# Hybrid differential-attention and state-space block, gated FFN, final norm

A Trainium2 kernel in Tile, and a series of changes to it. Each change is traced through the code, then its result is given.

The kernel streams 253 weight chunks of 2048 columns through three `raw` slots, splits each into a rounded part and a remainder, all but the first of them in `w_split`, and multiplies them on the tensor engine against activations split the same way. `step` loads chunks up to two ahead, splits one ahead, runs one chunk's matmuls into `psp` tiles, evicts the result and then drains queued attention and state-space tasks. Four attention pairs and four state-space groups fill `mixt`; the output projection of it is added to `x1`, the FFN fills `hhl`, and the down projection adds to `x1` before the final norm. SBUF pools are opened and closed by phase, with `mixp` and `pb` on the right side and the others on the left. Generated semaphores order the conflicting reads and writes of a tile, except between two tensor engine instructions, which get queue order only, and a slot is reused only after all accesses of its former tile.

## The inputs

The reference program's inputs, by name, type and shape:

~~~text
x: float32 [1, 256, 2048]
norm_mix_w: float32 [1, 2048]
w_in: float32 [1, 2048, 11296]
lambda_q1: float32 [1, 128]
lambda_k1: float32 [1, 128]
lambda_q2: float32 [1, 128]
lambda_k2: float32 [1, 128]
subln_w: float32 [1, 256]
conv_w: float32 [1, 4, 3072]
conv_b: float32 [1, 3072]
dt_bias: float32 [1, 32]
a_log: float32 [1, 32]
d_skip: float32 [1, 32]
ssm_norm_w: float32 [1, 2048]
w_out: float32 [1, 4096, 2048]
norm_ffn_w: float32 [1, 2048]
w_gate: float32 [1, 2048, 5632]
w_up: float32 [1, 2048, 5632]
w_down: float32 [1, 5632, 2048]
norm_final_w: float32 [2048]
~~~

## The kernel

This version passes the check below.

~~~python
import math
from contextlib import ExitStack
import numpy as np
import concourse.bass as bass
import concourse.tile as tile
from concourse import mybir
from concourse._compat import with_exitstack
F32 = mybir.dt.float32
F32R = mybir.dt.float32r
AF = mybir.ActivationFunctionType
ALU = mybir.AluOpType
AX = mybir.AxisListType
PSUM = bass.MemoryType.PSUM
P = 128
D = 2048
T = 256
KT = D // P
AH = 8
SH = 32
SG = 4
NCONV = 24
DFF = 5632
NF = DFF // 512
MIX_ORDER = (4, 5, 6, 0, 1, 2, 7, 3)
LAM0 = 0.8 - 0.6 * math.exp(-0.3 * 0)
QSC = 128.0 ** -0.5
MASKED = -1e37
C_MIX, C_FFN, C_CW, C_CB, C_LAM = 0, 16, 32, 128, 152
NCOLS = 156
R_DTB, R_ALOG, R_DSK, R_SUB, R_SSM, R_FIN = 0, 32, 64, 96, 352, 2400
NROWS = 4448
K_ID, K_U, K_G, K_ND = 0, 128, 256, 384
NCST = 640
@with_exitstack
def block_kernel(ctx: ExitStack, tc: tile.TileContext, wst, xT, xtm, cols, rows, cst, out):
    nc = tc.nc
    V, A, G, PE = nc.vector, nc.scalar, nc.gpsimd, nc.tensor
    base = ctx.enter_context(tc.tile_pool(name="base", bufs=1))
    psp = ctx.enter_context(tc.tile_pool(name="psp", bufs=4, space=PSUM))
    def pst():
        return psp.tile([P, 512], F32, tag="ps", name="ps")
    def pmm():
        return psp.tile([P, 512], F32, tag="mm", name="pm")
    def pad(pool, n):
        pool.tile([P, n], F32, name="pad")
    def f32(ap):
        return ap.bitcast(F32)
    def mul(o, a, b):
        V.tensor_tensor(o, a, b, op=ALU.mult)
    def add(o, a, b):
        V.tensor_tensor(o, a, b, op=ALU.add)
    def stt(o, a, s, b, op0, op1):
        V.scalar_tensor_tensor(out=o, in0=a, scalar=s, in1=b, op0=op0, op1=op1)
    def bc_in(ap, n):
        return ap.unsqueeze(2).to_broadcast([ap.shape[0], ap.shape[1], n])
    def bc_out(ap, n):
        return ap.unsqueeze(1).to_broadcast([ap.shape[0], n, ap.shape[1]])
    colt = base.tile([P, NCOLS], F32, name="colt")
    cs = base.tile([P, NCST], F32, name="cs")
    rowt = base.tile([P, R_SSM], F32, name="rowt")
    nhalf = base.tile([P, 2], F32, name="nhalf")
    ones = base.tile([P, P], F32, name="ones")
    A.dma_start(colt, cols)
    G.memset(nhalf, -0.5)
    G.memset(ones, 1.0)
    ident = cs[:, K_ID:K_ID + P]
    U = cs[:, K_U:K_U + P]
    nd = cs[:, K_ND:K_ND + 2 * P]
    def rsqrt(o, ssq, n, eps):
        w = ssq.shape[1]
        G.tensor_scalar(out=o, in0=ssq, scalar1=1.0 / n, scalar2=eps, op0=ALU.mult, op1=ALU.add)
        G.tensor_tensor(out=o, in0=o, in1=nhalf[:, 0:w], op=ALU.pow)
    NCHUNK = wst.shape[0]
    raws, parts, loaded, ready = {}, {}, set(), set()
    def w_dma(i, pieces=1):
        if i >= NCHUNK or i in loaded:
            return
        loaded.add(i)
        raw = base.tile([P, 2048], F32, tag="raw", name="raw", bufs=3)
        raws[i] = raw
        n = 2048 // pieces
        for j in range(pieces):
            nc.sync.dma_start(raw[:, j * n:(j + 1) * n], wst[i, :, j * n:(j + 1) * n])
    def w_split(i):
        if i >= NCHUNK or i in ready:
            return
        ready.add(i)
        raw = raws.pop(i)
        got = []
        for hf in range(2):
            r = raw[:, hf * 1024:(hf + 1) * 1024]
            hi = base.tile([P, 1024], F32R, tag="whi", name="whi", bufs=4)
            lo = base.tile([P, 1024], F32R, tag="wlo", name="wlo", bufs=4)
            A.copy(hi, r)
            V.tensor_tensor(lo, r, f32(hi), op=ALU.subtract)
            got.append((hi, lo))
        parts[i] = got
    class Side:
        def __init__(self):
            self.tasks, self.ran = [], -1
        def later(self, cost, fn, wait=0):
            self.tasks.append((cost, fn, Stream.i + wait if wait else None))
        def drain(self, budget):
            while self.tasks and budget > 0:
                cost, fn, came = self.tasks[0]
                if came is not None and (Stream.i < came or Stream.i == self.ran):
                    break
                self.tasks.pop(0)
                fn()
                self.ran = Stream.i
                budget -= cost
            return budget
    ssd, att = Side(), Side()
    def drain(budget):
        ssd.drain(att.drain(budget))
    def drain_all(q):
        while q.tasks:
            q.ran = -1
            q.tasks = [(c, fn, None) for c, fn, _ in q.tasks]
            q.drain(1e9)
    class Stream:
        i = 0
    def step(mm, budget, post=None):
        i = Stream.i
        w_dma(i)
        w_dma(i + 1)
        w_dma(i + 2)
        w_split(i)
        w_split(i + 1)
        mm(parts.pop(i))
        if post is not None:
            post()
        drain(budget)
        Stream.i += 1
    def mm_feat(pm, hl):
        def run(got):
            for hf in range(2):
                hi, lo = got[hf]
                for k in range(8):
                    kk = hf * 8 + k
                    c = slice(k * P, (k + 1) * P)
                    PE.matmul(pm, hi[:, c], hl[:, kk, :], start=(kk == 0), stop=False)
                    PE.matmul(pm[:, 0:T], lo[:, c], hl[:, kk, 0:T], start=False, stop=(kk == KT - 1))
        return run
    def mm_tok(pms, hl, k0, first, last, toks=(0, 1)):
        def run(got):
            for hf in range(2):
                hi, lo = got[hf]
                for t in toks:
                    for k in range(2):
                        kk = k0 + hf * 2 + k
                        w = slice(k * 512, (k + 1) * 512)
                        xh = hl[:, kk, t * P:(t + 1) * P]
                        xl = hl[:, kk, T + t * P:T + (t + 1) * P]
                        s = first and hf == 0 and k == 0
                        e = last and hf == 1 and k == 1
                        PE.matmul(pms[t], xh, hi[:, w], start=s, stop=False)
                        PE.matmul(pms[t], xh, lo[:, w], start=False, stop=False)
                        PE.matmul(pms[t], xl, hi[:, w], start=False, stop=e)
        return run
    xhl = base.tile([P, KT, 2 * T], F32R, tag="xhl", name="xhl")
    dramp = ctx.enter_context(tc.tile_pool(name="dramp", bufs=1, space=bass.MemoryType.DRAM))
    phase_mix, phase_a, phase_att = ExitStack(), ExitStack(), ExitStack()
    mixp = phase_mix.enter_context(tc.tile_pool(name="mixp", bufs=1, side="right"))
    mixt = mixp.tile([P, 32, T], F32, name="mixt")
    pt = phase_att.enter_context(tc.tile_pool(name="pt", bufs=1))
    pa = phase_a.enter_context(tc.tile_pool(name="pa", bufs=1))
    A.copy(nhalf[:, 1:2], nhalf[:, 0:1])
    warm = psp.tile([P, 512], F32, tag="ps", name="warm")
    for _ in range(9):
        PE.matmul(warm[:, 0:P], ones, ones, start=True, stop=True)
    loaded.add(0)
    raws[0] = base.tile([P, 2048], F32, tag="raw", name="raw", bufs=3)
    xrs = []
    for qd in range(4):
        xr = pt.tile([P, 4, T], F32, tag="v", name="xr", bufs=2)
        xrs.append(xr)
        if qd == 0:
            for k in range(4):
                nc.sync.dma_start(xr[:, k, :], xT[:, k, :])
                nc.sync.dma_start(raws[0][:, k * 512:(k + 1) * 512], wst[0, :, k * 512:(k + 1) * 512])
        else:
            nc.sync.dma_start(xr, xT[:, qd * 4:(qd + 1) * 4, :])
            w_dma(qd, 2)
    nc.sync.dma_start(cs, cst)
    nc.sync.dma_start(rowt, rows[:, 0:R_SSM].to_broadcast([P, R_SSM]))
    def x_split(k):
        xr = xrs[k // 4][:, k % 4, :]
        w = colt[:, C_MIX + k:C_MIX + k + 1]
        A.activation(xhl[:, k, 0:T], xr, AF.Copy, scale=w)
        stt(xhl[:, k, T:2 * T], xr, w, f32(xhl[:, k, 0:T]), ALU.mult, ALU.subtract)
    pm0 = [pmm() for _ in range(4)]
    for qd in range(4):
        got = []
        for j in range(4):
            k = qd * 4 + j
            x_split(k)
            if qd == 0:
                r = raws[0][:, j * 512:(j + 1) * 512]
                hi = base.tile([P, 1024], F32R, tag="whi", name="whi", bufs=4)
                lo = base.tile([P, 1024], F32R, tag="wlo", name="wlo", bufs=4)
                A.copy(hi[:, 0:512], r)
                V.tensor_tensor(lo[:, 0:512], r, f32(hi[:, 0:512]), op=ALU.subtract)
                got.append((hi, lo, 0))
        if qd == 0:
            raws.pop(0)
        else:
            w_split(qd)
            for hi, lo in parts.pop(qd):
                got += [(hi, lo, 0), (hi, lo, 512)]
        for j in range(4):
            k = qd * 4 + j
            hi, lo, o = got[j]
            for c in range(4):
                w = slice(o + c * P, o + (c + 1) * P)
                PE.matmul(pm0[c], hi[:, w], xhl[:, k, :], start=(k == 0), stop=False)
                PE.matmul(pm0[c][:, 0:T], lo[:, w], xhl[:, k, 0:T], start=False, stop=(k == KT - 1))
    Stream.i = 4
    w_dma(4)
    w_dma(5)
    ssq = pt.tile([P, 2, 2], F32, name="ssq")
    def sum_squares():
        for t in range(2):
            for j in range(2):
                xr = pt.tile([P, 1024], F32, tag="v", name="xs", bufs=2)
                nc.sync.dma_start(xr, xtm[t, :, j * 1024:(j + 1) * 1024])
                A.activation(xr, xr, AF.Square, accum_out=ssq[:, t, j:j + 1])
    rstd = pt.tile([P, 2], F32, name="rstd")
    rs0 = pt.tile([P, 2], F32, name="rs0")
    rbc = pt.tile([P, T], F32, name="rbc")
    rbq = pt.tile([P, T], F32, name="rbq")
    def diag_tokens(pool, r, tag="dg", n=P):
        dgs = [pool.tile([P, n], F32, tag=tag, name="dg", bufs=2)[:, 0:P] for _ in range(2)]
        for t in range(2):
            V.tensor_scalar_mul(dgs[t], ident, r[:, t:t + 1])
        return dgs
    def bcast_tokens(dgs, o):
        ps = pst()
        for t in range(2):
            PE.matmul(ps[:, t * P:(t + 1) * P], ones, dgs[t], start=True, stop=True)
        A.copy(o, ps[:, 0:T])
    nlam = pt.tile([P, 1], F32, name="nlam")
    lp = pt.tile([P, 2], F32, name="lp")
    le = pt.tile([P, 2], F32, name="le")
    sub08 = pt.tile([P, T], F32, name="sub08")
    def make_rstd():
        add(rs0, ssq[:, :, 0], ssq[:, :, 1])
        rsqrt(rstd, rs0, D, 1e-6)
        return diag_tokens(pt, rstd)
    def make_scales(dgs):
        bcast_tokens(dgs, rbc)
        V.tensor_scalar_mul(rbq, rbc, QSC)
        mul(lp, colt[:, C_LAM:C_LAM + 2], colt[:, C_LAM + 2:C_LAM + 4])
        ps = pst()
        PE.matmul(ps[:, 0:2], ones, lp, start=True, stop=True)
        A.activation(le, ps[:, 0:2], AF.Exp)
        V.tensor_sub(nlam, le[:, 1:2], le[:, 0:1])
        V.tensor_scalar_add(nlam, nlam, -LAM0)
        V.tensor_scalar_mul(sub08, rowt[:, R_SUB:R_SUB + T], 1.0 - LAM0)
    def evict_sum(pool, pm, o):
        r = pool.tile([P, T], F32, tag="evr", name="evr", bufs=2)
        A.copy(r, pm[:, T:2 * T])
        add(o, pm[:, 0:T], r)
    def evict_feat(pool, pm, o, scale):
        evict_sum(pool, pm, o)
        mul(o, o, scale)
    dt = pa.tile([P, 2, SH], F32, name="dt")
    adt = pa.tile([P, 2, SH], F32, name="adt")
    acs = pa.tile([P, 2, SH], F32, name="acs")
    acd = dramp.tile([SH, T], F32, name="acd")
    dec0 = pa.tile([P, SH], F32, name="dec0")
    ea1 = pa.tile([P, SH], F32, name="ea1")
    def flat(ap):
        return ap.rearrange("p a b -> p (a b)")
    def make_dt(pm):
        dr = pa.tile([P, T], F32, tag="up", name="dr", bufs=2)
        evict_feat(pt, pm, dr, rbc)
        ps = pst()
        for t in range(2):
            PE.transpose(ps[:, t * SH:(t + 1) * SH], dr[0:SH, t * P:(t + 1) * P], ident[0:SH, 0:SH])
        s = [pa.tile([P, 2, SH], F32, tag=f"dts{j}", name=f"dts{j}") for j in range(4)]
        v, e, t2, pl = s
        for t in range(2):
            add(v[:, t, :], ps[:, t * SH:(t + 1) * SH], rowt[:, R_DTB:R_DTB + SH])
        stt(e, v, -1.0, v, ALU.mult, ALU.min)
        A.activation(e, e, AF.Exp)
        V.tensor_scalar_add(t2, e, 2.0)
        V.reciprocal(t2, t2)
        mul(e, e, t2)
        mul(t2, e, e)
        V.tensor_scalar_mul(pl, t2, 1.0 / 15.0)
        for c in (13, 11, 9, 7, 5, 3):
            stt(pl, pl, 1.0 / c, t2, ALU.add, ALU.mult)
        stt(pl, pl, 1.0, e, ALU.add, ALU.mult)
        V.tensor_scalar_max(v, v, 0.0)
        stt(dt, pl, 2.0, v, ALU.mult, ALU.add)
        ae = pa.tile([P, SH], F32, name="ae")
        A.activation(ae, rowt[:, R_ALOG:R_ALOG + SH], AF.Exp)
        stt(adt, dt, -1.0, bc_out(ae, 2), ALU.mult, ALU.mult)
        ps = pst()
        PE.matmul(ps[:, 0:SH], cs[:, K_G:K_G + P], adt[:, 0, :], start=True, stop=True)
        for c in range(2):
            PE.matmul(ps[:, (c + 1) * SH:(c + 2) * SH], U, adt[:, c, :], start=True, stop=True)
        A.activation(dec0, ps[:, 0:SH], AF.Exp)
        A.activation(ea1, ps[:, 2 * SH:3 * SH], AF.Exp)
        V.tensor_copy(flat(acs), ps[:, SH:3 * SH])
        ps = pst()
        for c in range(2):
            PE.transpose(ps[0:SH, c * P:(c + 1) * P], acs[:, c, :], ident)
        act = pa.tile([SH, T], F32, name="act")
        A.copy(act, ps[0:SH, 0:T])
        nc.sync.dma_start(acd, act)
    def conv(pm, j, o):
        up = pa.tile([P, T + 3], F32, tag="up", name="up", bufs=2)
        G.memset(up[:, 0:3], 0.0)
        evict_feat(pt, pm, up[:, 3:T + 3], rbc)
        acc = pa.tile([P, T], F32, tag="acc", name="acc", bufs=2)
        cw = lambda s: colt[:, C_CW + s * NCONV + j:C_CW + s * NCONV + j + 1]
        A.activation(acc, up[:, 0:T], AF.Identity, scale=cw(0), bias=colt[:, C_CB + j:C_CB + j + 1])
        for s in range(1, 4):
            stt(acc, up[:, s:s + T], cw(s), acc, ALU.mult, ALU.add)
        A.activation(o, acc, AF.Silu)
    def ssm_group(g):
        h0 = g * 8
        Bf = pa.tile([P, T], F32, tag="Bf", name="Bf", bufs=2)
        Cf = pa.tile([P, T], F32, tag="Cf", name="Cf", bufs=2)
        Bt = pa.tile([P, P], F32, tag="Bt", name="Bt", bufs=2)
        y = pa.tile([P, 2, 512], F32, tag="y", name="y", bufs=1)
        X = pa.tile([P, 2, 512], F32, tag="X", name="X", bufs=1)
        cbm = pa.tile([P, 2, P], F32, tag="cbm", name="cbm", bufs=1)
        st = pa.tile([P, 512], F32, tag="st", name="st", bufs=1)
        pxs = {}
        def q8(ap):
            return ap.rearrange("p (h q) -> p h q", q=64)
        def bt():
            ps = pst()
            PE.transpose(ps[:, 0:P], Bf[:, 0:P], ident)
            V.tensor_copy(Bt, ps[:, 0:P])
        def cb():
            ps = pst()
            for c in range(2):
                s = slice(c * P, (c + 1) * P)
                PE.matmul(ps[:, s], Bf[:, s], Cf[:, s], start=True, stop=True)
            mul(cbm, ps[:, 0:T].rearrange("p (c l) -> p c l", c=2), bc_out(U, 2))
        def xs_block(b, sil):
            for c in range(2):
                if b == 0:
                    pxs[c] = pst()
                PE.transpose(pxs[c][:, b * P:(b + 1) * P], sil[:, c * P:(c + 1) * P], ident)
        def xs_done():
            for c in range(2):
                mul(q8(X[:, c, :]), q8(pxs[c]), bc_in(dt[:, c, h0:h0 + 8], 64))
                mul(q8(y[:, c, :]), q8(pxs[c]), bc_in(rowt[:, R_DSK + h0:R_DSK + h0 + 8], 64))
        def state():
            Xd = pa.tile([P, 512], F32, tag="Xd", name="Xd", bufs=1)
            mul(q8(Xd), q8(X[:, 0, :]), bc_in(dec0[:, h0:h0 + 8], 64))
            ps = pst()
            PE.matmul(ps, Bt, Xd, start=True, stop=True)
            A.copy(st, ps)
        ys = {}
        def diag(c, hh):
            keep = {}
            def run():
                L = pa.tile([P, 4, P], F32, tag="L", name="L", bufs=2)
                for r in range(4):
                    h = hh * 4 + r
                    V.tensor_scalar(out=L[:, r, :], in0=acr[0][:, h, c * P:(c + 1) * P],
                                    scalar1=acs[:, c, h0 + h:h0 + h + 1], scalar2=0.0,
                                    op0=ALU.subtract, op1=ALU.min)
                A.activation(flat(L), flat(L), AF.Exp)
                mul(L, L, bc_out(cbm[:, c, :], 4))
                keep[0] = L
            def run2():
                if hh == 0:
                    ys[c] = pst()
                for r in range(4):
                    w = slice((hh * 4 + r) * 64, (hh * 4 + r + 1) * 64)
                    PE.matmul(ys[c][:, w], keep[0][:, r, :], X[:, c, w], start=True, stop=True)
            return run, run2
        def y_done(c):
            def run():
                add(y[:, c, :], ys[c], y[:, c, :])
                if c == 1:
                    ps = pst()
                    PE.matmul(ps, Cf[:, P:T], st, start=True, stop=True)
                    yo = pa.tile([P, 512], F32, tag="Xd", name="yo", bufs=1)
                    mul(q8(yo), q8(ps), bc_in(ea1[:, h0:h0 + 8], 64))
                    add(y[:, c, :], y[:, c, :], yo)
            return run
        def gate(t, pz):
            s = pa.tile([P, 512], F32, tag="sz", name="sz", bufs=2)
            A.activation(s, pz, AF.Silu, scale=rstd[:, t:t + 1])
            def run():
                mul(s, y[:, t, :], s)
                q = pa.tile([P, 2], F32, tag="zq", name="zq", bufs=2)
                jk = pst()
                A.activation(jk, s, AF.Square, accum_out=q[:, 0:1])
                rsqrt(q[:, 1:2], q[:, 0:1], 512, 1e-5)
                stt(s, s, q[:, 1:2], wz[0], ALU.mult, ALU.mult)
            def run2():
                ps = pst()
                for b in range(4):
                    PE.transpose(ps[:, b * P:(b + 1) * P], s[:, b * P:(b + 1) * P], ident)
                A.copy(mixt[:, 16 + 4 * g:20 + 4 * g, t * P:(t + 1) * P], ps.rearrange("p (b t) -> p b t", b=4))
            return run, run2
        wz, acr = [], []
        def rows_in():
            wz.append(pa.tile([P, 512], F32, tag="wz", name="wz", bufs=1))
            nc.sync.dma_start(wz[0], rows[:, R_SSM + g * 512:R_SSM + (g + 1) * 512].to_broadcast([P, 512]))
            acr.append(pa.tile([P, 8, T], F32, tag="acr", name="acr", bufs=1))
            row = acd[h0:h0 + 8, :].rearrange("h t -> (h t)").unsqueeze(0).to_broadcast([P, 8 * T])
            nc.sync.dma_start(acr[0], row.rearrange("p (h t) -> p h t", h=8))
        def run_group(budget):
            ssd.later(0, rows_in)
            for what in range(6):
                pm = pmm()
                if what == 0:
                    post = lambda pm=pm: (conv(pm, 16 + g, Bf), ssd.later(0.3, bt, 2))
                elif what == 1:
                    post = lambda pm=pm: (conv(pm, 20 + g, Cf), ssd.later(0.4, cb, 2))
                else:
                    b = what - 2
                    def post(pm=pm, b=b):
                        sil = pa.tile([P, T], F32, tag="sil", name="sil", bufs=3)
                        conv(pm, 4 * g + b, sil)
                        ssd.later(0.1, lambda: xs_block(b, sil), 2)
                step(mm_feat(pm, xhl), budget, post)
            ssd.later(2.4, xs_done, True)
            ssd.later(0.7, state, True)
            tasks = [diag(c, hh) for c in range(2) for hh in range(2)]
            for j in range(4):
                ssd.later(1.4, tasks[j][0], j == 0)
                if j > 0:
                    ssd.later(0.1, tasks[j - 1][1], True)
                if j == 2:
                    ssd.later(0.6, y_done(0), True)
            ssd.later(0.1, tasks[3][1], True)
            ssd.later(1.8, y_done(1), True)
            pz = [pmm(), pmm()]
            for kq in range(4):
                post = None
                if kq == 3:
                    def post():
                        two = [gate(t, pz[t]) for t in range(2)]
                        for part in range(2):
                            for t in range(2):
                                ssd.later(1.3 - 1.2 * part, two[t][part], t == 0)
                step(mm_tok(pz, xhl, kq * 4, kq == 0, kq == 3), budget, post)
        return run_group
    def attention_pair(pr, budget, before_v=None):
        qk = {}
        vh = pt.tile([P, 2, 512], F32R, tag="v", name="vh", bufs=2)
        vl = pt.tile([P, 2, 512], F32R, tag="v", name="vl", bufs=2)
        def head(hh):
            h = 2 * pr + hh
            slope = 2.0 ** -(h + 1)
            def scores(qb):
                st = {}
                def run1():
                    nk = P * (qb + 1)
                    ps = pst()
                    for c in range(2):
                        PE.matmul(ps[:, c * nk:(c + 1) * nk], qk[hh, 0, c][:, qb * P:(qb + 1) * P],
                                  qk[hh, 1, c][:, 0:nk], start=True, stop=True)
                    sc = pt.tile([P, 2, T], F32, tag="sc", name="sc", bufs=2)
                    stt(sc[:, :, 0:nk], bc_out(nd[:, T - nk:T], 2), slope,
                        ps[:, 0:2 * nk].rearrange("p (c k) -> p c k", c=2), ALU.mult, ALU.add)
                    sm = pt.tile([P, 8], F32, tag="sm", name="sm", bufs=4)
                    V.tensor_reduce(out=sm[:, 0:2], in_=sc[:, :, 0:nk], op=ALU.max, axis=AX.X, negate=True)
                    for c in range(2):
                        A.activation(sc[:, c, 0:nk], sc[:, c, 0:nk], AF.Exp, bias=sm[:, c:c + 1],
                                     accum_out=sm[:, 2 + c:3 + c])
                    V.reciprocal(sm[:, 4:6], sm[:, 2:4])
                    stt(sm[:, 6:7], sm[:, 2:3], nlam, sm[:, 5:6], ALU.mult, ALU.mult)
                    stt(sc[:, 0, 0:nk], sc[:, 1, 0:nk], sm[:, 6:7], sc[:, 0, 0:nk], ALU.mult, ALU.add)
                    st["sm"], st["sc"] = sm, sc
                def run2():
                    nk = P * (qb + 1)
                    sc = st["sc"]
                    ps2 = pst()
                    for b in range(qb + 1):
                        PE.transpose(ps2[:, b * P:(b + 1) * P], sc[:, 0, b * P:(b + 1) * P], ident)
                    ph = pt.tile([P, 2 * P], F32R, tag="ph", name="ph", bufs=4)
                    pl = pt.tile([P, 2 * P], F32R, tag="pl", name="pl", bufs=4)
                    A.copy(ph[:, 0:nk], ps2[:, 0:nk])
                    V.tensor_tensor(pl[:, 0:nk], ps2[:, 0:nk], f32(ph[:, 0:nk]), op=ALU.subtract)
                    st["p"] = ph, pl
                def run3():
                    sm, (ph, pl) = st["sm"], st["p"]
                    po = pst()
                    for b in range(qb + 1):
                        k, w = slice(b * P, (b + 1) * P), slice(hh * T, (hh + 1) * T)
                        PE.matmul(po[:, 0:T], ph[:, k], vh[:, b, w], start=(b == 0), stop=False)
                        PE.matmul(po[:, 0:T], ph[:, k], vl[:, b, w], start=False, stop=False)
                        PE.matmul(po[:, 0:T], pl[:, k], vh[:, b, w], start=False, stop=(b == qb))
                    o = pt.tile([P, T], F32, tag="o", name="o", bufs=2)
                    A.activation(po[:, T:2 * T], po[:, 0:T], AF.Square, scale=sm[:, 4:5], accum_out=sm[:, 7:8])
                    A.activation(o, po[:, 0:T], AF.Copy, scale=sm[:, 4:5])
                    rg = pt.tile([P, 1], F32, tag="rg", name="rg", bufs=2)
                    rsqrt(rg, sm[:, 7:8], T, 1e-5)
                    stt(o, o, rg, sub08, ALU.mult, ALU.mult)
                    st["o"] = o
                def run4():
                    o = st["o"]
                    ps3 = pst()
                    for b in range(2):
                        PE.transpose(ps3[:, b * P:(b + 1) * P], o[:, b * P:(b + 1) * P], ident)
                    A.copy(mixt[:, 2 * h:2 * h + 2, qb * P:(qb + 1) * P],
                           ps3[:, 0:T].rearrange("p (b t) -> p b t", b=2))
                return [(1.8, run1), (0.1, run2), (0.5, run3), (0.1, run4)]
            return scores(0), scores(1)
        def queue(two, parts):
            for part in parts:
                for qb in range(2):
                    cost, fn = two[qb][part]
                    att.later(cost, fn, qb == 0)
        def qk_tile(hh, w, c):
            qk[hh, w, c] = pt.tile([P, T], F32, tag=f"qk{w}{c}", name=f"qk{w}{c}", bufs=2)
            return qk[hh, w, c]
        def qk_steps(hh):
            for w in range(2):
                for c in range(2):
                    pm = pmm()
                    def post():
                        evict_feat(pt, pm, qk_tile(hh, w, c), rbq if w == 0 else rbc)
                    step(mm_feat(pm, xhl), budget, post)
        def first_steps():
            w_split(4)
            dgs = []
            for w in range(2):
                for c in range(2):
                    evict_sum(pt, pm0[2 * w + c], qk_tile(0, w, c))
            for w in range(2):
                for c in range(2):
                    pm = pmm()
                    def post():
                        evict_sum(pt, pm, qk_tile(1, w, c))
                        if (w, c) == (0, 0):
                            sum_squares()
                        elif (w, c) == (0, 1):
                            dgs.extend(make_rstd())
                        elif (w, c) == (1, 0):
                            make_scales(dgs)
                            for ww in range(2):
                                for cc in range(2):
                                    mul(qk[0, ww, cc], qk[0, ww, cc], rbc if ww else rbq)
                                    if (1, ww, cc) in qk:
                                        mul(qk[1, ww, cc], qk[1, ww, cc], rbc if ww else rbq)
                            heads.append(head(0))
                            queue(heads[0], (0, 1))
                        else:
                            mul(qk[1, w, c], qk[1, w, c], rbc)
                    step(mm_feat(pm, xhl), budget, post)
            heads.append(head(1))
            queue(heads[1], (0, 1))
        heads = []
        if pr == 0:
            first_steps()
        for hh in range(2 if pr else 0):
            qk_steps(hh)
            heads.append(head(hh))
            queue(heads[hh], (0, 1))
        if before_v is not None:
            before_v()
        pv = [pmm(), pmm()]
        for kq in range(4):
            post = None
            if kq == 3:
                def post():
                    for t in range(2):
                        A.activation(vh[:, t, :], pv[t], AF.Copy, scale=rstd[:, t:t + 1])
                        stt(vl[:, t, :], pv[t], rstd[:, t:t + 1], f32(vh[:, t, :]), ALU.mult, ALU.subtract)
                    for two in heads:
                        queue(two, (2, 3))
            step(mm_tok(pv, xhl, kq * 4, kq == 0, kq == 3), budget, post)
    BUD = 2.4
    attention_pair(0, BUD)
    pdt = pmm()
    step(mm_feat(pdt, xhl), BUD, lambda: make_dt(pdt))
    ssm_group(0)(BUD)
    attention_pair(1, BUD)
    ssm_group(1)(BUD)
    attention_pair(2, BUD)
    ssm_group(2)(BUD)
    ssm_group(3)(BUD)
    NE = 5
    mixhl = {}
    split = set()
    def mix_split(kq):
        if kq in split:
            return
        split.add(kq)
        m = mixt[:, kq * 4:kq * 4 + 4, :]
        A.copy(mixhl[kq][:, :, 0:T], m)
        V.tensor_tensor(mixhl[kq][:, :, T:2 * T], m, f32(mixhl[kq][:, :, 0:T]), op=ALU.subtract)
    def ssd_done():
        drain_all(ssd)
        phase_a.close()
        pb = phase_mix.enter_context(tc.tile_pool(name="pb", bufs=1, side="right"))
        for kq in MIX_ORDER[:NE]:
            mixhl[kq] = pb.tile([P, 4, 2 * T], F32R, name=f"mixhl{kq}")
        pad(pb, 208)
        for kq in MIX_ORDER[:3]:
            ssd.later(2.3, lambda kq=kq: mix_split(kq), True)
    attention_pair(3, BUD, ssd_done)
    sq = base.tile([P, 2, 4], F32, name="sq")
    phase_late = ExitStack()
    for n in range(4):
        pms = [pmm(), pmm()]
        for j, kq in enumerate(MIX_ORDER):
            if n == 0:
                mix_split(kq)
                if j == NE - 1:
                    drain_all(att)
                    phase_att.close()
                    px = ctx.enter_context(tc.tile_pool(name="px", bufs=1))
                    pad(px, 472)
                    pl = phase_late.enter_context(tc.tile_pool(name="pl", bufs=1))
                    for m in MIX_ORDER[NE:]:
                        mixhl[m] = pl.tile([P, 4, 2 * T], F32R, name=f"mixhl{m}")
                    x1 = px.tile([P, 2, D], F32, name="x1")
                    nc.sync.dma_start(x1, xtm.rearrange("t p d -> p t d"))
                    x1hl = base.tile([P, KT, 2 * T], F32R, tag="xhl", name="x1hl")
                if j < 7:
                    mix_split(MIX_ORDER[j + 1])
            post = None
            if j == 7:
                def post(n=n, pms=pms):
                    for t in range(2):
                        xx = x1[:, t, n * 512:(n + 1) * 512]
                        add(xx, pms[t], xx)
                        ps = pst()
                        for b in range(4):
                            PE.transpose(ps[:, b * P:(b + 1) * P], xx[:, b * P:(b + 1) * P], ident)
                        jk = pst()
                        A.activation(jk, xx, AF.Square, accum_out=sq[:, t, n:n + 1])
                        for b in range(4):
                            k = 4 * n + b
                            w = colt[:, C_FFN + k:C_FFN + k + 1]
                            o = x1hl[:, k, :]
                            A.activation(o[:, t * P:(t + 1) * P], ps[:, b * P:(b + 1) * P], AF.Copy, scale=w)
                            stt(o[:, T + t * P:T + (t + 1) * P], ps[:, b * P:(b + 1) * P], w,
                                f32(o[:, t * P:(t + 1) * P]), ALU.mult, ALU.subtract)
            step(mm_tok(pms, mixhl[kq], 0, j == 0, j == 7), BUD, post)
    phase_late.close()
    phase_mix.close()
    rst2 = base.tile([P, 2], F32, name="rst2")
    V.tensor_reduce(out=rst2, in_=sq, op=ALU.add, axis=AX.X)
    rsqrt(rst2, rst2, D, 1e-6)
    pc = ctx.enter_context(tc.tile_pool(name="pc", bufs=1))
    pad(pc, 512)
    hhl = pc.tile([P, 4 * NF, 2 * T], F32R, name="hhl")
    rbc2 = pc.tile([P, T], F32, name="rbc2")
    dgs2 = diag_tokens(pc, rst2, "s", T)
    for f in range(4 * NF):
        pg, pu = pmm(), pmm()
        got = []
        def post_gate():
            if f == 0:
                bcast_tokens(dgs2, rbc2)
            s = pc.tile([P, T], F32, tag="s", name="s", bufs=2)
            got.append(s)
            evict_feat(pc, pg, s, rbc2)
            A.activation(s, s, AF.Silu)
        def post_up():
            s = got[0]
            u = pc.tile([P, T], F32, tag="u", name="u", bufs=1)
            evict_feat(pc, pu, u, rbc2)
            mul(u, u, s)
            A.copy(hhl[:, f, 0:T], u)
            V.tensor_tensor(hhl[:, f, T:2 * T], u, f32(hhl[:, f, 0:T]), op=ALU.subtract)
        step(mm_feat(pg, x1hl), 0, post_gate)
        step(mm_feat(pu, x1hl), 0, post_up)
    wf = base.tile([P, D], F32, tag="xhl", name="wf")
    nc.sync.dma_start(wf, rows[:, R_FIN:R_FIN + D].to_broadcast([P, D]))
    sq3 = base.tile([P, 2, 4], F32, name="sq3")
    early = base.tile([P, 2], F32, name="early")
    rst3 = base.tile([P, 2], F32, name="rst3")
    def add_out(n, pms, t):
        w = slice(n * 512, (n + 1) * 512)
        xx = x1[:, t, w]
        add(xx, pms[t], xx)
        jk = pst()
        A.activation(jk, xx, AF.Square, accum_out=sq3[:, t, n:n + 1])
        if n < 3:
            mul(xx, xx, wf[:, w])
    def finish(t):
        r = rst3[:, t:t + 1]
        G.tensor_scalar(out=r, in0=sq3[:, t, 3:4], scalar1=1.0 / D, scalar2=early[:, t:t + 1], op0=ALU.mult, op1=ALU.add)
        G.tensor_tensor(out=r, in0=r, in1=nhalf[:, 0:1], op=ALU.pow)
        for j in (0, 1, 3, 2):
            w = slice(j * 512, (j + 1) * 512)
            xx = x1[:, t, w]
            if j == 3:
                stt(xx, xx, r, wf[:, w], ALU.mult, ALU.mult)
            elif j == 0:
                V.tensor_scalar_mul(xx, xx, r)
            else:
                A.activation(xx, xx, AF.Copy, scale=r)
            nc.sync.dma_start(out[t, :, w], xx)
    for n in range(4):
        pms = [pmm(), pmm()]
        for kq in range(NF - 2 if n == 3 else NF):
            post = None
            if kq == NF - 1:
                def post(n=n, pms=pms):
                    for t in range(2):
                        add_out(n, pms, t)
            step(mm_tok(pms, hhl, kq * 4, kq == 0, kq == NF - 1), 0, post)
    for t in range(2):
        V.tensor_reduce(out=early[:, t:t + 1], in_=sq3[:, t, 0:3], op=ALU.add, axis=AX.X)
    V.tensor_scalar(out=early, in0=early, scalar1=1.0 / D, scalar2=1e-6, op0=ALU.mult, op1=ALU.add)
    i = Stream.i
    w_split(i)
    w_split(i + 1)
    for t in range(2):
        for j in range(2):
            mm_tok(pms, hhl, (NF - 2 + j) * 4, False, j == 1, [t])(parts[i + j])
        add_out(3, pms, t)
        finish(t)
def _layout(x, norm_mix_w, w_in, lambda_q1, lambda_k1, lambda_q2, lambda_k2, subln_w, conv_w, conv_b, dt_bias,
            a_log, d_skip, ssm_norm_w, w_out, norm_ffn_w, w_gate, w_up, w_down, norm_final_w):
    def feat(w, c0):
        return w[:, c0:c0 + P].reshape(KT, P, P).transpose(1, 0, 2).reshape(P, 2048)
    def tok(w, kq, c0):
        return w[kq * 512:(kq + 1) * 512, c0:c0 + 512].reshape(4, P, 512).transpose(1, 0, 2).reshape(P, 2048)
    wi = w_in[0]
    chunks = []
    def pair(g):
        got = []
        for h in (2 * g, 2 * g + 1):
            four = [feat(wi, base + h * 256 + c * P) for base in (0, 2048) for c in range(2)]
            if h == 0:
                four = np.stack(four).reshape(4, P, 4, 4, P).transpose(2, 1, 3, 0, 4).reshape(4, P, 2048)
            got += list(four)
        return got + [tok(wi, kq, 4096 + g * 512) for kq in range(4)]
    def group(g):
        got = [feat(wi, 8192 + 2048 + g * P), feat(wi, 8192 + 2560 + g * P)]
        got += [feat(wi, 8192 + (4 * g + b) * P) for b in range(4)]
        return got + [tok(wi, kq, 6144 + g * 512) for kq in range(4)]
    chunks += pair(0) + [feat(np.pad(wi[:, 11264:11296], ((0, 0), (0, P - SH))), 0)] + group(0)
    chunks += pair(1) + group(1) + pair(2) + group(2) + group(3) + pair(3)
    for n in range(4):
        chunks += [tok(w_out[0], kq, n * 512) for kq in MIX_ORDER]
    for f in range(4 * NF):
        chunks += [feat(w_gate[0], f * P), feat(w_up[0], f * P)]
    for n in range(4):
        chunks += [tok(w_down[0], kq, n * 512) for kq in range(NF)]
    wst = np.stack(chunks)
    xT = np.ascontiguousarray(x[0].T.reshape(KT, P, T).transpose(1, 0, 2))
    xtm = np.ascontiguousarray(x[0].reshape(2, P, D))
    cols = np.concatenate([
        norm_mix_w[0].reshape(16, P).T, norm_ffn_w[0].reshape(16, P).T,
        conv_w[0].reshape(4 * NCONV, P).T, conv_b[0].reshape(NCONV, P).T,
        lambda_q1[0][:, None], lambda_q2[0][:, None], lambda_k1[0][:, None], lambda_k2[0][:, None]], axis=1)
    rows = np.concatenate([dt_bias[0], a_log[0], d_skip[0], subln_w[0], ssm_norm_w[0], norm_final_w])[None, :]
    i = np.arange(P)
    dist = 128 + i[:, None] - np.arange(2 * P)[None, :]
    cst = np.concatenate([
        np.eye(P), (i[:, None] <= i[None, :]), (i[:, None] > i[None, :]),
        np.where(dist >= 0, -dist, MASKED)], axis=1).astype(np.float32)
    c = np.ascontiguousarray
    return {"wst": wst, "xT": xT, "xtm": xtm, "cols": c(cols), "rows": c(rows), "cst": cst}
def kernel(**inputs):
    import concourse.bacc as bacc
    from concourse.bass_utils import run_bass_kernel_spmd
    laid = _layout(**{k: np.asarray(v) for k, v in inputs.items()})
    nc = bacc.Bacc("TRN2", target_bir_lowering=False, num_devices=1)
    arrays, args = {}, []
    for name, a in laid.items():
        arrays[f"in_{name}"] = a
        args.append(nc.dram_tensor(f"in_{name}", a.shape, mybir.dt.from_np(a.dtype), kind="ExternalInput").ap())
    out = nc.dram_tensor("out_0", (2, P, D), F32, kind="ExternalOutput").ap()
    with tile.TileContext(nc, schedule_with_timeline_sim=True) as tc:
        block_kernel(tc, *args, out)
    r = run_bass_kernel_spmd(nc, [arrays], core_ids=[0])
    return r.results[0]["out_0"].reshape(1, T, D)
~~~

## The check

Each version is built for the chip and then run in the instruction-level simulator with its race detector on. The run must end, and the outputs must be finite and agree with the reference within bounds. A version can fail by a data race (a PSUM bank conflict among them), a semaphore race, a deadlock, NaN or inf, wrong values, a read of memory that it has not written, or a refusal by the build. The simulator fills memory that was never written with NaN and refuses most reads of bytes that still belong to an earlier tile. Tile gives a tile its slot at its first write; tiles of one tag take their slots in the order in which the code first writes them, while other ready work may be reordered; a deadlock over slots is found when the kernel is built.

## Change 1, to the kernel above

~~~diff
--- before.py
+++ after.py
@@ -614,7 +614,6 @@
                     drain_all(att)
                     phase_att.close()
                     px = ctx.enter_context(tc.tile_pool(name="px", bufs=1))
-                    pad(px, 472)
                     pl = phase_late.enter_context(tc.tile_pool(name="pl", bufs=1))
                     for m in MIX_ORDER[NE:]:
                         mixhl[m] = pl.tile([P, 4, 2 * T], F32R, name=f"mixhl{m}")
@@ -681,12 +680,12 @@
         xx = x1[:, t, w]
         add(xx, pms[t], xx)
         jk = pst()
-        A.activation(jk, xx, AF.Square, accum_out=sq3[:, t, n:n + 1])
+        A.activation(jk, xx, AF.Square, scale=D ** -0.5, accum_out=sq3[:, t, n:n + 1])
         if n < 3:
             mul(xx, xx, wf[:, w])
     def finish(t):
         r = rst3[:, t:t + 1]
-        G.tensor_scalar(out=r, in0=sq3[:, t, 3:4], scalar1=1.0 / D, scalar2=early[:, t:t + 1], op0=ALU.mult, op1=ALU.add)
+        V.tensor_scalar(out=r, in0=sq3[:, t, 3:4], scalar1=early[:, t:t + 1], scalar2=None, op0=ALU.add)
         G.tensor_tensor(out=r, in0=r, in1=nhalf[:, 0:1], op=ALU.pow)
         for j in (0, 1, 3, 2):
             w = slice(j * 512, (j + 1) * 512)
@@ -697,7 +696,8 @@
                 V.tensor_scalar_mul(xx, xx, r)
             else:
                 A.activation(xx, xx, AF.Copy, scale=r)
-            nc.sync.dma_start(out[t, :, w], xx)
+            q = A if t == 1 and j in (1, 2) else nc.sync
+            q.dma_start(out[t, :, w], xx)
     for n in range(4):
         pms = [pmm(), pmm()]
         for kq in range(NF - 2 if n == 3 else NF):
@@ -709,7 +709,7 @@
             step(mm_tok(pms, hhl, kq * 4, kq == 0, kq == NF - 1), 0, post)
     for t in range(2):
         V.tensor_reduce(out=early[:, t:t + 1], in_=sq3[:, t, 0:3], op=ALU.add, axis=AX.X)
-    V.tensor_scalar(out=early, in0=early, scalar1=1.0 / D, scalar2=1e-6, op0=ALU.mult, op1=ALU.add)
+    V.tensor_scalar_add(early, early, 1e-6)
     i = Stream.i
     w_split(i)
     w_split(i + 1)
~~~

The change drops the pad in `px`, moves the final norm's division by `D` into the `Square` activation, adds `early` on the vector engine, and issues two output stores from the scalar queue. Two things are to be checked: whether `sq3` and `early` each carry the factor 1/`D` exactly once and 1e-6 enters once, and whether each store sends its quarter of `x1` after its final scaling.

`add_out` squares with `scale=D ** -0.5`. The Trainium skill's page "ScalarE activation tables: per-element evaluation and per-set limits" states that the scale is applied before the function and that the accumulator adds the results. Each `sq3[:, t, n:n + 1]` is therefore its quarter's sum of squares over 2048. `V.tensor_reduce` adds quarters 0 to 2 into `early`, and `V.tensor_scalar_add(early, early, 1e-6)` adds the constant. `finish` adds quarter 3 to `early` and raises the sum to -0.5. Every quarter carries 1/`D` once, and 1e-6 enters once.

`finish` takes `j` as 0, 1, 3, 2. Quarters 0 to 2 already hold `wf` from `add_out` and receive `r` from the vector engine (0) or `AF.Copy` (1, 2). Quarter 3 receives `r` and `wf` in one `stt`. The store follows in the same trip and reads the same `xx`, so its generated wait covers that write on either queue. Targets `out[t, :, w]` are disjoint.

The removed `pad(px, 472)` returned no handle; its loss frees 1888 bytes beside `x1`.

Verdict: it passes the check.

Result: the version passed the check.

## Change 2, on top of change 1

~~~diff
--- before.py
+++ after.py
@@ -41,8 +41,6 @@
         return psp.tile([P, 512], F32, tag="ps", name="ps")
     def pmm():
         return psp.tile([P, 512], F32, tag="mm", name="pm")
-    def pad(pool, n):
-        pool.tile([P, n], F32, name="pad")
     def f32(ap):
         return ap.bitcast(F32)
     def mul(o, a, b):
@@ -229,8 +227,8 @@
     rs0 = pt.tile([P, 2], F32, name="rs0")
     rbc = pt.tile([P, T], F32, name="rbc")
     rbq = pt.tile([P, T], F32, name="rbq")
-    def diag_tokens(pool, r, tag="dg", n=P):
-        dgs = [pool.tile([P, n], F32, tag=tag, name="dg", bufs=2)[:, 0:P] for _ in range(2)]
+    def diag_tokens(pool, r):
+        dgs = [pool.tile([P, P], F32, tag="dg", name="dg", bufs=2) for _ in range(2)]
         for t in range(2):
             V.tensor_scalar_mul(dgs[t], ident, r[:, t:t + 1])
         return dgs
@@ -599,7 +597,6 @@
         pb = phase_mix.enter_context(tc.tile_pool(name="pb", bufs=1, side="right"))
         for kq in MIX_ORDER[:NE]:
             mixhl[kq] = pb.tile([P, 4, 2 * T], F32R, name=f"mixhl{kq}")
-        pad(pb, 208)
         for kq in MIX_ORDER[:3]:
             ssd.later(2.3, lambda kq=kq: mix_split(kq), True)
     attention_pair(3, BUD, ssd_done)
@@ -647,23 +644,19 @@
     V.tensor_reduce(out=rst2, in_=sq, op=ALU.add, axis=AX.X)
     rsqrt(rst2, rst2, D, 1e-6)
     pc = ctx.enter_context(tc.tile_pool(name="pc", bufs=1))
-    pad(pc, 512)
     hhl = pc.tile([P, 4 * NF, 2 * T], F32R, name="hhl")
     rbc2 = pc.tile([P, T], F32, name="rbc2")
-    dgs2 = diag_tokens(pc, rst2, "s", T)
+    dgs2 = diag_tokens(pc, rst2)
     for f in range(4 * NF):
         pg, pu = pmm(), pmm()
-        got = []
+        s = pc.tile([P, T], F32, tag="s", name="s", bufs=2)
+        u = pc.tile([P, T], F32, tag="u", name="u", bufs=2)
         def post_gate():
             if f == 0:
                 bcast_tokens(dgs2, rbc2)
-            s = pc.tile([P, T], F32, tag="s", name="s", bufs=2)
-            got.append(s)
             evict_feat(pc, pg, s, rbc2)
             A.activation(s, s, AF.Silu)
         def post_up():
-            s = got[0]
-            u = pc.tile([P, T], F32, tag="u", name="u", bufs=1)
             evict_feat(pc, pu, u, rbc2)
             mul(u, u, s)
             A.copy(hhl[:, f, 0:T], u)
@@ -680,12 +673,12 @@
         xx = x1[:, t, w]
         add(xx, pms[t], xx)
         jk = pst()
-        A.activation(jk, xx, AF.Square, scale=D ** -0.5, accum_out=sq3[:, t, n:n + 1])
+        A.activation(jk, xx, AF.Square, accum_out=sq3[:, t, n:n + 1])
         if n < 3:
             mul(xx, xx, wf[:, w])
     def finish(t):
         r = rst3[:, t:t + 1]
-        V.tensor_scalar(out=r, in0=sq3[:, t, 3:4], scalar1=early[:, t:t + 1], scalar2=None, op0=ALU.add)
+        G.tensor_scalar(out=r, in0=sq3[:, t, 3:4], scalar1=1.0 / D, scalar2=early[:, t:t + 1], op0=ALU.mult, op1=ALU.add)
         G.tensor_tensor(out=r, in0=r, in1=nhalf[:, 0:1], op=ALU.pow)
         for j in (0, 1, 3, 2):
             w = slice(j * 512, (j + 1) * 512)
~~~

The change removes the remaining pads, gives `diag_tokens` its own tag, allocates `s` and `u` at the top of the FFN loop, and edits the scaling in `add_out` and `finish`. Two things are to be checked: whether `post_up` multiplies by the `s` that `post_gate` wrote for the same `f`, and whether `early` and the scaled `sq3` term reach `finish` in the same units.

`s` and `u` are allocated at the top of each trip with two slots apiece. The two `step` calls of that trip run `post_gate` and `post_up` at once, so both closures see the same `s`: `evict_feat(pc, pg, s, rbc2)` and the `Silu` write it, and `mul(u, u, s)` reads it for the same `f`. The two `dg` tiles have their own tag and are read at `f == 0`. This place holds.

`add_out` now squares without a scale, so each `sq3` entry is a raw sum over 512 columns. `finish` multiplies `sq3[:, t, 3:4]` by `scalar1=1.0 / D` and adds `early`. The line that prepares `early` stays as in the version it starts from: `V.tensor_scalar_add(early, early, 1e-6)`, after a plain reduction of `sq3[:, t, 0:3]`. It contains no division by `D`.

With a mean square of m in every quarter, the last quarter gives 0.25 m and `early` gives 1536 m + 1e-6. The power is taken of about 1536.25 m instead of m, so `r` is about 39 times too small, and `finish` puts that `r` on all four quarters of the output.

Verdict: it gives wrong values.

Result: the version gave wrong values.

~~~text
output 0 (1, 256, 2048): relative error 9.745e-01 (under 2e-2 is asked for); farthest at (0, 0, 1119): -0.3623131215572357 for -14.384283065795898
~~~

## Change 3, to the kernel above

This one passes the check and is taken as given; later changes start from it.

~~~diff
--- before.py
+++ after.py
@@ -599,7 +599,6 @@
         pb = phase_mix.enter_context(tc.tile_pool(name="pb", bufs=1, side="right"))
         for kq in MIX_ORDER[:NE]:
             mixhl[kq] = pb.tile([P, 4, 2 * T], F32R, name=f"mixhl{kq}")
-        pad(pb, 208)
         for kq in MIX_ORDER[:3]:
             ssd.later(2.3, lambda kq=kq: mix_split(kq), True)
     attention_pair(3, BUD, ssd_done)
~~~

## Change 4, on top of change 3

~~~diff
--- before.py
+++ after.py
@@ -41,8 +41,6 @@
         return psp.tile([P, 512], F32, tag="ps", name="ps")
     def pmm():
         return psp.tile([P, 512], F32, tag="mm", name="pm")
-    def pad(pool, n):
-        pool.tile([P, n], F32, name="pad")
     def f32(ap):
         return ap.bitcast(F32)
     def mul(o, a, b):
@@ -229,8 +227,8 @@
     rs0 = pt.tile([P, 2], F32, name="rs0")
     rbc = pt.tile([P, T], F32, name="rbc")
     rbq = pt.tile([P, T], F32, name="rbq")
-    def diag_tokens(pool, r, tag="dg", n=P):
-        dgs = [pool.tile([P, n], F32, tag=tag, name="dg", bufs=2)[:, 0:P] for _ in range(2)]
+    def diag_tokens(pool, r):
+        dgs = [pool.tile([P, P], F32, tag="dg", name="dg", bufs=2) for _ in range(2)]
         for t in range(2):
             V.tensor_scalar_mul(dgs[t], ident, r[:, t:t + 1])
         return dgs
@@ -613,7 +611,6 @@
                     drain_all(att)
                     phase_att.close()
                     px = ctx.enter_context(tc.tile_pool(name="px", bufs=1))
-                    pad(px, 472)
                     pl = phase_late.enter_context(tc.tile_pool(name="pl", bufs=1))
                     for m in MIX_ORDER[NE:]:
                         mixhl[m] = pl.tile([P, 4, 2 * T], F32R, name=f"mixhl{m}")
@@ -647,23 +644,19 @@
     V.tensor_reduce(out=rst2, in_=sq, op=ALU.add, axis=AX.X)
     rsqrt(rst2, rst2, D, 1e-6)
     pc = ctx.enter_context(tc.tile_pool(name="pc", bufs=1))
-    pad(pc, 512)
     hhl = pc.tile([P, 4 * NF, 2 * T], F32R, name="hhl")
     rbc2 = pc.tile([P, T], F32, name="rbc2")
-    dgs2 = diag_tokens(pc, rst2, "s", T)
+    dgs2 = diag_tokens(pc, rst2)
     for f in range(4 * NF):
         pg, pu = pmm(), pmm()
-        got = []
+        s = pc.tile([P, T], F32, tag="s", name="s", bufs=2)
+        u = pc.tile([P, T], F32, tag="u", name="u", bufs=2)
         def post_gate():
             if f == 0:
                 bcast_tokens(dgs2, rbc2)
-            s = pc.tile([P, T], F32, tag="s", name="s", bufs=2)
-            got.append(s)
             evict_feat(pc, pg, s, rbc2)
             A.activation(s, s, AF.Silu)
         def post_up():
-            s = got[0]
-            u = pc.tile([P, T], F32, tag="u", name="u", bufs=1)
             evict_feat(pc, pu, u, rbc2)
             mul(u, u, s)
             A.copy(hhl[:, f, 0:T], u)
@@ -680,7 +673,7 @@
         xx = x1[:, t, w]
         add(xx, pms[t], xx)
         jk = pst()
-        A.activation(jk, xx, AF.Square, accum_out=sq3[:, t, n:n + 1])
+        A.activation(jk, xx, AF.Square, scale=D ** -0.5, accum_out=sq3[:, t, n:n + 1])
         if n < 3:
             mul(xx, xx, wf[:, w])
     def finish(t):
~~~

The change removes the remaining pads, gives `diag_tokens` its own tag, allocates `s` and `u` at the top of the FFN loop, and adds a scale to the `Square` in `add_out`. Two things are to be checked: whether the `s`, `u` and `dg` slots in `pc` fit and are freed in time, and whether each sum in `sq3` is divided by `D` exactly once before `rst3`.

`pc` loses a pad of 2048 bytes and gains two `dg` tiles of 512 bytes and a second `u` slot of 1024, so its total is unchanged; `px` shrinks by 1888. The `dg` tiles are read by `bcast_tokens(dgs2, rbc2)` at `f == 0`. A trip's `s` is last read by `mul(u, u, s)` and its `u` by the subtraction into `hhl`, both inside the trip, so the slots are free for `f + 2`. This place holds.

`add_out` now squares with `scale=D ** -0.5`. The scale acts before the square, so each `sq3` entry is already its quarter's sum over 2048. The version it starts from still divides later: `early` is reduced from `sq3[:, t, 0:3]` and then passes through `scalar1=1.0 / D, scalar2=1e-6`, and `finish` applies `scalar1=1.0 / D` to `sq3[:, t, 3:4]`. Both parts are divided by 2048 a second time.

For a row of mean square m, the power is taken of m/2048 + 1e-6 where m + 1e-6 belongs. At m = 1 that makes `r` about 45 times too large, since the square root of 2048 is 45.25. Every quarter in `finish` is multiplied by this `r`, so the output is wrong throughout.

Verdict: it gives wrong values.

Result: the version gave wrong values.

~~~text
output 0 (1, 256, 2048): relative error 4.425e+01 (under 2e-2 is asked for); farthest at (0, 0, 1119): -650.9564819335938 for -14.384283065795898
~~~
